# A change to a kernel

A Trainium2 kernel in Tile. Each change is traced through the code before it is run; then its result is given, and at the end why.

## The inputs

From the reference program:

~~~python
D_MODEL = 2048
BATCH = 1
SEQ = 256
DEPTH = 2
N_EVEN = (DEPTH + 1) // 2
N_ODD = DEPTH // 2
DN_ALPHA = (2.0 * DEPTH) ** 0.25
DN_BETA = (8.0 * DEPTH) ** -0.25
LN_EPS = 1e-5
CS_BLOCK = 128
POOL_WIDTH = D_MODEL // 2
POOL_WINDOWS = (2, 4, 8, 16)
POOL_GROUPS = len(POOL_WINDOWS)
POOL_GROUP_DIM = POOL_WIDTH // POOL_GROUPS
SB_HEADS = 8
SB_HEAD_DIM = (D_MODEL - POOL_WIDTH) // SB_HEADS
SB_WIDTH = SB_HEADS * SB_HEAD_DIM
SB_BLOCK = 128
EVEN_IN = POOL_WIDTH + 3 * SB_WIDTH
EVEN_MIX = POOL_WIDTH + SB_WIDTH
SGU_WIDTH = D_MODEL
SGU_GROUPS = 8
SGU_GROUP_DIM = SGU_WIDTH // SGU_GROUPS
SGU_CHUNK = 128
ODD_IN = 2 * SGU_WIDTH
FFN_DIM = 5632
N_EXPERTS = 8
TOP_K = 2
EXPERT_DIM = 1408
kernel_name = 'hybrid_pool_stickbreak_sgu_moe_deepnorm'
_first_inputs = setup_inputs
_narrow_inputs = setup_inputs
~~~

The reference program's inputs, by name, type and shape:

~~~text
x: float32 [1, 256, 2048]
even_w_in: float32 [1, 2048, 4096]
even_pool_w: float32 [1, 4, 256, 256]
even_pool_scale: float32 [1, 1024]
even_w_out: float32 [1, 2048, 2048]
even_ln1_g: float32 [1, 2048]
even_ln1_b: float32 [1, 2048]
even_ffn_w_gu: float32 [1, 2048, 11264]
even_ffn_w_down: float32 [1, 5632, 2048]
even_ln2_g: float32 [1, 2048]
even_ln2_b: float32 [1, 2048]
odd_w_in: float32 [1, 2048, 4096]
odd_sgu_ln_g: float32 [1, 2048]
odd_sgu_ln_b: float32 [1, 2048]
odd_sgu_w: float32 [1, 8, 128, 128]
odd_sgu_b: float32 [1, 8, 128]
odd_w_out: float32 [1, 2048, 2048]
odd_ln1_g: float32 [1, 2048]
odd_ln1_b: float32 [1, 2048]
odd_router: float32 [1, 2048, 8]
odd_moe_w_gu: float32 [1, 8, 2048, 2816]
odd_moe_w_down: float32 [1, 8, 1408, 2048]
odd_ln2_g: float32 [1, 2048]
odd_ln2_b: float32 [1, 2048]
~~~

## The kernel

This version passes the check below. Parts that the changes do not touch are left out, as marked.

~~~python
import math
from contextlib import ExitStack
import numpy as np
import concourse.bass as bass
import concourse.tile as tile
from concourse import mybir
F32 = mybir.dt.float32
F32R = mybir.dt.float32r
BF16 = mybir.dt.bfloat16
I32 = mybir.dt.int32
AF = mybir.ActivationFunctionType
ALU = mybir.AluOpType
AX = mybir.AxisListType
P = 128
D = 2048
KC = D // P
NT = 2
CB = 512
NCB = D // CB
WINDOWS = (2, 4, 8, 16)
NEXP = 8
FF_BLOCKS = 5632 // CB
EXP_W = (512, 512, 384)
EXP_KC = 1408 // P
ALPHA = 4.0 ** 0.25
EPS = 1e-5
RSQRT_MAGIC = float(0x5F3759DF)
C_IDENT = 0
C_NSUF = 128
C_NONE = 256
C_NEG = 384
C_LT = 512
C_ONE = 640
C_IOTA1 = 768
C_IOTA8 = 896
C_MAIN = 904
C_BAND = C_MAIN
C_ALL = C_BAND + 4 * 384
def make_consts():
    c = np.zeros((P, C_ALL), np.float32)
    i = np.arange(P)
    c[:, C_IDENT:C_IDENT + P] = np.eye(P)
    c[:, C_NSUF:C_NSUF + P] = np.where(i[:, None] >= i[None, :], -1.0, 0.0)
    c[:, C_NONE:C_NONE + P] = -1.0
    c[:, C_NEG:C_NEG + P] = np.where(i[:, None] >= i[None, :], -1e30, 0.0)
    c[:, C_LT:C_LT + P] = i[:, None] < i[None, :]
    c[:, C_ONE:C_ONE + P] = 1.0
    c[:, C_IOTA1:C_IOTA1 + P] = i[None, :] + 1
    c[:, C_IOTA8:C_IOTA8 + NEXP] = np.arange(NEXP)[None, :] - NEXP
    pos = np.arange(2 * P)
    for g, w in enumerate(WINDOWS):
# ... lines 52 to 59 left out
class Trunk:
    def __init__(self, ctx, tc, i, out):
        self.ctx, self.tc, self.nc, self.i, self.out = ctx, tc, tc.nc, i, out
    def pool(self, name, bufs=1, side=None, space=None):
        kw = {} if space is None else {"space": space}
        return self.tc.tile_pool(name=name, bufs=bufs, side=side, **kw)
    def acc(self):
        return self.pacc.tile([P, CB], F32, tag="acc", name="acc")
    def ps(self):
# ... lines 69 to 98 stand in the diff
    def transpose4(self, src, n=4):
        ps = self.ps()
        for j in range(n):
            self.nc.tensor.transpose(ps[:, j * P:(j + 1) * P], src[:, j * P:(j + 1) * P], self.ident)
        return ps
    def load_gb(self, g, b, units=False):
        res = []
        for v in (g, b):
            if units:
                ts = [self.unit("gb", F32, [P, D // 2]) for _ in range(2)]
                for k, u in enumerate(ts):
                    self.nc.sync.dma_start(u, v[k * (D // 2):(k + 1) * (D // 2)].partition_broadcast(P))
                res.append([ts[n // 2][:, (n % 2) * CB:(n % 2 + 1) * CB] for n in range(NCB)])
            else:
                r = self.praw.tile([P, D], F32, tag="raw", name="gb")
                self.nc.sync.dma_start(r, v.partition_broadcast(P))
                res.append([r[:, n * CB:(n + 1) * CB] for n in range(NCB)])
        return res
    def stats_tile(self):
        return self.psm.tile([P, NCB, 6], F32, tag="stats", name="stats", bufs=4)
    def rstd(self, stats):
        nc, s = self.nc, self.psm
        mv = s.tile([P, 2], F32, tag="mv", name="mv", bufs=4)
        nc.vector.bn_aggr(mv, stats)
        v = s.tile([P, 1], F32, tag="lnv", name="lnv", bufs=4)
        y = s.tile([P, 1], F32, tag="lny", name="lny", bufs=4)
        q = s.tile([P, 1], F32, tag="lnq", name="lnq", bufs=4)
        nc.vector.tensor_scalar(v, mv[:, 1:2], EPS, None, ALU.add)
        nc.vector.tensor_scalar(y.bitcast(I32), v.bitcast(I32), -0.5, RSQRT_MAGIC, ALU.mult, ALU.add)
        for _ in range(3):
            nc.vector.scalar_tensor_tensor(q, y, v, y, ALU.mult, ALU.mult)
# ... lines 130 to 135 stand in the diff
        v.scalar_tensor_tensor(x if out is None else out, x, rstd, B, ALU.mult, ALU.add)
    def add_stats(self, t, n, acc, stats, first):
        nc = self.nc
        hs = self.h[t][:, n * CB:(n + 1) * CB]
        if first:
            nc.vector.scalar_tensor_tensor(hs, hs, ALPHA, acc, ALU.mult, ALU.add)
        else:
# ... lines 143 to 160 stand in the diff
            xh, xl = xT[t, k // 8]
            return xh[:, k % 8, :], xl[:, k % 8, :]
        return lhs
# ... lines 164 to 176 stand in the diff
            self.band = pa.tile([P, 4 * 384], F32, tag="band", name="band", bufs=1)
            self.poolw = pa.tile([P, 4, 2, 256], F32, tag="poolw", name="poolw", bufs=1)
            self.pscale = pa.tile([P, 8], F32, tag="pscale", name="pscale", bufs=1)
            self.negm = pa.tile([P, P], BF16, tag="negm", name="negm", bufs=1)
            self.identb = pa.tile([P, P], BF16, tag="identb", name="identb", bufs=1)
            nc.vector.tensor_copy(self.negm, self.c[:, C_NEG:C_NEG + P])
            nc.vector.tensor_copy(self.identb, self.ident)
            self.mixA = None
            self.mixP = None
# ... lines 186 to 194 stand in the diff
                    nc.sync.dma_start(self.pscale, i["even_pool_scale"])
                if n == 0:
                    for t in range(NT):
                        v[t] = self.unit("v", F32, [P, 1024])
                if 2 <= n < 6:
# ... lines 200 to 207 stand in the diff
                        tok = pa.tile([P, CB], F32, tag="tok", name="tok", bufs=2)
                        nc.scalar.mul(tok, acc, 1.0 / math.sqrt(P) if n % 2 == 0 else 1.0)
                        ps = self.transpose4(tok).rearrange("p (c t) -> p c t", c=4)
                        nc.vector.tensor_copy(qk[n][:, :, t * P:(t + 1) * P], ps)
                    else:
                        p = pa.tile([P, CB], F32, tag="p", name="p", bufs=3)
                        nc.scalar.copy(p, acc)
# ... lines 215 to 219 left out
        def mlhs(k, t):
# ... lines 221 to 223 left out
    def attention(self, half, qT, kT, v):
        nc, pa = self.nc, self.pa
        if self.mixA is None:
            self.mixA = {t: (self.unit("mAh"), self.unit("mAl")) for t in range(NT)}
        W = 3 * P
        for hl in range(4):
            head = half * 4 + hl
            Z = self.ps()
            mm = nc.tensor.matmul
            mm(Z[:, 0:256], kT[:, hl, 0:P], qT[:, hl, :], start=True, stop=False, skip_group_check=True)
            mm(Z[:, 256:W], kT[:, hl, P:], qT[:, hl, P:], start=False, stop=False, skip_group_check=True)
            mm(Z[:, 0:P], self.identb, self.negm, start=False, stop=False, skip_group_check=True)
            mm(Z[:, 256:W], self.identb, self.negm, start=False, stop=False, skip_group_check=True)
            L = pa.tile([P, W], F32, tag="attL", name="attL", bufs=2)
            nc.scalar.activation(L, Z[:, :W], AF.Abs)
            nc.scalar.activation(L, L, AF.Exp, scale=-1.0)
            nc.scalar.activation(L, L, AF.Ln, bias=1.0)
            nc.vector.scalar_tensor_tensor(L, Z[:, :W], 0.0, L, ALU.max, ALU.add)
            mm(Z[:, :W], self.c[:, C_NSUF:C_NSUF + P], L, start=False, stop=False, skip_group_check=True)
            mm(Z[:, P:256], self.c[:, C_NONE:C_NONE + P], L[:, 256:W], start=False, stop=True, skip_group_check=True)
            a = pa.tile([P, W], F32, tag="atta", name="atta", bufs=2)
            nc.scalar.activation(a, Z[:, :W], AF.Exp)
            O = self.ps()
            hs = slice(head * P, (head + 1) * P)
            mm(O[:, 0:256], v[0][:, hs], a[:, 0:256], start=True, stop=False, skip_group_check=True)
            mm(O[:, P:256], v[1][:, hs], a[:, 256:W], start=False, stop=True, skip_group_check=True)
            for t in range(NT):
                hi, lo = self.mixA[t]
                self.split_evac(O[:, t * P:(t + 1) * P], hi[:, head, :], lo[:, head, :])
    def pool_mixer(self, n, t):
        nc, pa = self.nc, self.pa
        mm = nc.tensor.matmul
        if self.mixP is None:
# ... lines 257 to 260 left out
        for gl in range(2):
            g = n * 2 + gl
            bo = g * 384
            ps = self.ps()
            for c in range(2):
                cs = slice(gl * 256 + c * P, gl * 256 + (c + 1) * P)
# ... lines 267 to 269 left out
                else:
                    mm(o, self.p[0][:, cs], self.band[:, bo + P:bo + 256], start=c == 0, stop=False,
                       skip_group_check=True)
                    mm(o, self.p[1][:, cs], self.band[:, bo + 256:bo + 384], start=False, stop=True,
                       skip_group_check=True)
# ... lines 275 to 281 left out
            for d in range(2):
# ... lines 283 to 286 left out
                nc.vector.scalar_tensor_tensor(lo[:, ch, :], ys, sc, hi[:, ch, :].bitcast(F32),
                                               ALU.mult, ALU.subtract)
    def out_proj(self, w, lhs, g, b):
        stats = [self.stats_tile() for _ in range(NT)]
        for n in range(NCB):
            groups = [(*self.load_split(w[n, kg], 4, CB), 4) for kg in range(4)]
            if n == NCB - 1:
                G, B = self.load_gb(g, b)
            for t in range(NT):
# ... lines 296 to 302 stand in the diff
        with self.pool("ffn", side="right") as pf:
            def gate_up(j):
                accs = {}
                hT = {}
                for u in range(2):
                    groups = [(*self.load_split(i["even_ffn_gu"][j, u, kg], 4, CB), 4) for kg in range(4)]
                    for t in range(NT):
                        accs[u, t] = self.block(groups, lhs, t)
                        if u == 1:
                            hT[t] = self.swiglu(pf, accs[0, t], accs[1, t], CB, 4, "f")
                return hT
            def down(j, hT, last):
                groups = [(*self.load_split(i["even_ffn_down"][j, n], 4, CB), 4) for n in range(NCB)]
                order = [(t, n) for t in range(NT) for n in range(NCB)] if last else \
                        [(t, n) for n in range(NCB) for t in range(NT)]
                G = B = None
                if last:
                    G, B = self.load_gb(i["even_ln2_g"], i["even_ln2_b"])
                for t, n in order:
                    acc = self.block([groups[n]], lambda k, t: (hT[t][0][:, k, :], hT[t][1][:, k, :]), t)
                    self.add_stats(t, n, acc, stats[t] if last else None, j == 0)
                return G, B
# ... lines 325 to 330 stand in the diff
            G, B = down(FF_BLOCKS - 1, prev, True)
        return stats, G, B
    def swiglu(self, pf, gate, up, w, nch, tag):
        nc = self.nc
        s = pf.tile([P, CB], F32, tag="silu", name="silu", bufs=2)
        nc.scalar.activation(s[:, :w], gate[:, :w], AF.Silu)
        nc.vector.tensor_tensor(s[:, :w], s[:, :w], up[:, :w], ALU.mult)
        ps = self.transpose4(s, nch)
        hi = pf.tile([P, 4, P], F32R, tag="hTh", name="hTh", bufs=4)
        lo = pf.tile([P, 4, P], F32R, tag="hTl", name="hTl", bufs=4)
# ... lines 341 to 347 stand in the diff
        with self.pool("sgu", side="right") as pg:
            wT = pg.tile([P, 8, P], F32, tag="sguw", name="sguw", bufs=1)
            bB = pg.tile([P, 8, P], F32, tag="sgub", name="sgub", bufs=1)
            v = {(t, hf): pg.tile([P, 1024], F32, tag="sguv", name="sguv", bufs=4)
                 for t in range(NT) for hf in range(2)}
            mT = {}
            stats = [self.stats_tile() for _ in range(NT)]
            G = B = None
            for n in range(8):
                groups = [(*self.load_split(i["odd_w_in"][n, kg], 4, CB), 4) for kg in range(4)]
                if n == 1:
                    nc.sync.dma_start(wT, i["odd_sgu_w"].rearrange("p (g t) -> p g t", g=8))
# ... lines 360 to 365 stand in the diff
                    acc = self.block(groups, lhs, t)
                    if n < 4:
                        vs = v[t, n // 2][:, (n % 2) * CB:(n % 2 + 1) * CB]
                        nc.scalar.activation(vs, acc, AF.Gelu_apprx_tanh)
                        nc.vector.bn_stats(stats[t][:, n, :], vs)
                        if n == 3:
                            mean, rstd = self.rstd(stats[t])
                            for q in range(4):
                                vs = v[t, q // 2][:, (q % 2) * CB:(q % 2 + 1) * CB]
                                self.ln_apply(vs, mean, rstd, G[q], B[q])
                                ps = self.ps()
# ... lines 377 to 381 left out
                                if q % 2 == 0:
                                    mT[t, q // 2] = self.unit("mT", F32)
                                nc.vector.tensor_tensor(
                                    mT[t, q // 2][:, (q % 2) * 4:(q % 2) * 4 + 4, :].rearrange(
                                        "p (g c) t -> p g c t", c=2),
                                    ps.rearrange("p (g c t) -> p g c t", g=2, c=2),
                                    bB[:, q * 2:q * 2 + 2, :].unsqueeze(2).to_broadcast([P, 2, 2, P]),
                                    ALU.add)
                    else:
                        q = n - 4
# ... lines 392 to 398 stand in the diff
                            mix[t, q // 2] = (self.unit("mxh"), self.unit("mxl"))
                        hi, lo = mix[t, q // 2]
                        self.split_evac(m, hi[:, cs, :], lo[:, cs, :])
        return self.lhs_of(mix)
    def moe(self, stats, G, B):
        nc, tc, i = self.nc, self.tc, self.i
        with self.pool("moe", side="right") as pm:
            self.pm = pm
            router = pm.tile([P, KC, NEXP], F32, tag="router", name="router", bufs=1)
            nc.sync.dma_start(router, i["odd_router"].rearrange("p (k e) -> p k e", k=KC))
# ... lines 409 to 421 stand in the diff
                    for j in range(4):
# ... lines 423 to 438 stand in the diff
                if t == 1:
                    mm(pp[:, :NEXP], self.c[:, C_ONE:C_ONE + P], sel[0], start=False, stop=True)
                pos1[t] = pm.tile([P, NEXP], F32, tag="pos1", name="pos1", bufs=2)
                nc.vector.scalar_tensor_tensor(pos1[t], pp[:, :NEXP], 1.0, sel[t], ALU.add, ALU.mult)
            cnt = self.ps()
            mm(cnt[:, :NEXP], self.c[:, C_ONE:C_ONE + P], sel[0], start=True, stop=False)
            mm(cnt[:, :NEXP], self.c[:, C_ONE:C_ONE + P], sel[1], start=False, stop=True)
# ... lines 446 to 492 stand in the diff
        def small(tag, w=NEXP):
            return s.tile([P, w], F32, tag=tag, name=tag, bufs=2)
        logits = small("logits")
        vec.tensor_copy(logits, lg[:, :NEXP])
        m8 = small("m8")
        vec.max(m8, logits)
        eq = small("eq")
        i8 = self.c[:, C_IOTA8:C_IOTA8 + NEXP]
# ... lines 501 to 515 left out
        vec.tensor_tensor(ex, m8[:, 1:2], m8[:, 0:1], ALU.subtract)
        nc.scalar.activation(ex, ex, AF.Exp)
        vec.tensor_scalar(w1, ex, 1.0, None, ALU.add)
        vec.reciprocal(w1, w1)
        vec.tensor_tensor(w2, ex, w1, ALU.mult)
        sel = small("sel")
        gates = small("gates")
        vec.tensor_tensor(sel, ohs[0], ohs[1], ALU.add)
# ... lines 524 to 570 stand in the diff
            for u in range(2):
                groups = []
                for kg in range(4):
                    if b < 2:
                        src = i["odd_moe_gu"][e, b * 2 + u, kg]
                    else:
                        src = i["odd_moe_gu2"][e, u, kg]
                    groups.append((*self.load_split(src, 4, w), 4))
# ... lines 579 to 587 stand in the diff
            groups = []
            for kg, kc in enumerate((4, 4, 3)):
                src = i["odd_moe_down"][e, n][:, kg * 4 * CB:kg * 4 * CB + kc * CB]
                groups.append((*self.load_split(src, kc, CB), kc))
            acc = self.block(groups, lhs, 0)
            yh = pm.tile([P, CB], F32R, tag="yh", name="yh", bufs=2)
            yl = pm.tile([P, CB], F32R, tag="yl", name="yl", bufs=2)
            nc.scalar.mul(yh, acc, gs)
            nc.vector.scalar_tensor_tensor(yl, acc, gs, yh.bitcast(F32), ALU.mult, ALU.subtract)
            for t in range(NT):
                ps = self.ps()
# ... lines 599 to 620 stand in the diff
        for t in range(NT):
            nc.sync.dma_start(self.h[t], i["x"][t * P:(t + 1) * P, :])
# ... lines 623 to 634 stand in the diff
    with ExitStack() as ctx:
        Trunk(ctx, tc, i, out).build()
def pack_cols(w, cols, kgroups, width):
    kc = w.shape[0] // (P * kgroups)
    v = np.stack([w[:, c:c + width] for c in cols])
    v = v.reshape(len(cols), kgroups, kc, P, width)
    return np.ascontiguousarray(v.transpose(0, 1, 3, 2, 4)).reshape(len(cols), kgroups, P, kc * width)
def layouts(x, even_w_in, even_pool_w, even_pool_scale, even_w_out, even_ln1_g, even_ln1_b,
            even_ffn_w_gu, even_ffn_w_down, even_ln2_g, even_ln2_b,
# ... lines 644 to 657 left out
    wo = pack_cols(even_w_out[0], range(0, D, CB), 4, CB)
    a["even_w_out"] = np.ascontiguousarray(wo[:, [2, 3, 0, 1]])
    for n, v in (("even_ln1_g", even_ln1_g), ("even_ln1_b", even_ln1_b), ("even_ln2_g", even_ln2_g),
                 ("even_ln2_b", even_ln2_b), ("odd_ln1_g", odd_ln1_g), ("odd_ln1_b", odd_ln1_b),
                 ("odd_ln2_g", odd_ln2_g), ("odd_ln2_b", odd_ln2_b),
                 ("odd_sgu_ln_g", odd_sgu_ln_g), ("odd_sgu_ln_b", odd_sgu_ln_b)):
        a[n] = np.ascontiguousarray(v[0])
    ff = FF_BLOCKS * CB
    cols = [c for j in range(FF_BLOCKS) for c in (j * CB, ff + j * CB)]
    a["even_ffn_gu"] = pack_cols(even_ffn_w_gu[0], cols, 4, CB).reshape(FF_BLOCKS, 2, 4, P, 4 * CB)
# ... lines 668 to 673 stand in the diff
    a["odd_router"] = np.ascontiguousarray(
        odd_router[0].reshape(KC, P, NEXP).transpose(1, 0, 2)).reshape(P, KC * NEXP)
    ed = EXP_KC * P
    gu = odd_moe_w_gu[0]
    a["odd_moe_gu"] = np.stack([pack_cols(gu[x], [0, ed, CB, ed + CB], 4, CB) for x in range(NEXP)])
    a["odd_moe_gu2"] = np.stack([pack_cols(gu[x], [2 * CB, ed + 2 * CB], 4, EXP_W[2]) for x in range(NEXP)])
    wd = odd_moe_w_down[0].reshape(NEXP, EXP_KC, P, NCB, CB)
    a["odd_moe_down"] = np.ascontiguousarray(wd.transpose(0, 3, 2, 1, 4)).reshape(NEXP, NCB, P, EXP_KC * CB)
# ... lines 682 to 696 left out
~~~

## The check

Each version is built for the chip and then run in the instruction-level simulator with its race detector on. The run must end, and the outputs must be finite and agree with the reference within bounds. A version can fail by a data race, a semaphore race, a deadlock, NaN or inf, wrong values, a read of memory that it has not written, or a refusal by the build. The simulator fills memory that was never written with NaN and refuses most reads of bytes that still belong to an earlier tile. Tile gives a tile its slot at its first write; tiles of one tag take their slots in the order in which the code first writes them, while other ready work may be reordered; a deadlock over slots is found when the kernel is built.

## Change 1, to the kernel above

~~~diff
--- before.py
+++ after.py
@@ -69,30 +69,38 @@
         return self.pps.tile([P, CB], F32, tag="ps", name="ps")
     def unit(self, name, dt=F32R, shape=None):
         return self.punit.tile(shape or [P, 8, P], dt, tag="unit", name=name)
-    def load_split(self, src, kc, w):
+    def load_split(self, src, kc, w, parts=1):
         nc = self.nc
         raw = self.praw.tile([P, kc, w], F32, tag="raw", name="raw")
-        nc.sync.dma_start(raw, src.rearrange("p (k n) -> p k n", k=kc))
         wh = self.pw.tile([P, kc, w], F32R, tag="wh", name="wh")
         wl = self.pw.tile([P, kc, w], F32R, tag="wl", name="wl")
-        nc.scalar.copy(wh, raw)
-        nc.vector.tensor_tensor(wl, raw, wh.bitcast(F32), ALU.subtract)
+        src = src.rearrange("p (k n) -> p k n", k=kc)
+        step = kc // parts
+        for q in range(0, kc, step):
+            qs = slice(q, q + step)
+            nc.sync.dma_start(raw[:, qs, :], src[:, qs, :])
+            nc.scalar.copy(wh[:, qs, :], raw[:, qs, :])
+            nc.vector.tensor_tensor(wl[:, qs, :], raw[:, qs, :], wh[:, qs, :].bitcast(F32), ALU.subtract)
         return wh, wl
     def mm3(self, acc, xh, xl, wh, wl, first, last):
         mm = self.nc.tensor.matmul
         mm(acc, xh, wh, start=first, stop=False)
         mm(acc, xh, wl, start=False, stop=False)
         mm(acc, xl, wh, start=False, stop=last)
+    def blocks(self, groups, lhs, tiles, w=CB):
+        accs = {t: self.acc() for t in tiles}
+        n = sum(g[2] for g in groups)
+        k0 = 0
+        for wh, wl, kc in groups:
+            for t in tiles:
+                for j in range(kc):
+                    k = k0 + j
+                    xh, xl = lhs(k, t)
+                    self.mm3(accs[t][:, :w], xh, xl, wh[:, j, :], wl[:, j, :], k == 0, k == n - 1)
+            k0 += kc
+        return accs
     def block(self, groups, lhs, t, w=CB):
-        acc = self.acc()
-        n = sum(g[2] for g in groups)
-        k = 0
-        for wh, wl, kc in groups:
-            for j in range(kc):
-                xh, xl = lhs(k, t)
-                self.mm3(acc[:, :w], xh, xl, wh[:, j, :], wl[:, j, :], k == 0, k == n - 1)
-                k += 1
-        return acc
+        return self.blocks(groups, lhs, [t], w)[t]
     def split_evac(self, src, hi, lo):
         self.nc.scalar.copy(hi, src)
         self.nc.vector.tensor_tensor(lo, src, hi.bitcast(F32), ALU.subtract)
@@ -130,6 +138,10 @@
             nc.vector.tensor_scalar(q, q, -0.5, 1.5, ALU.mult, ALU.add)
             nc.vector.tensor_tensor(y, y, q, ALU.mult)
         return mv[:, 0:1], y
+    def nmr(self, mean, rstd):
+        r = self.psm.tile([P, 1], F32, tag="nmr", name="nmr", bufs=4)
+        self.nc.vector.scalar_tensor_tensor(r, mean, -1.0, rstd, ALU.mult, ALU.mult)
+        return r
     def ln_apply(self, x, mean, rstd, G, B, out=None):
         v = self.nc.vector
         v.scalar_tensor_tensor(x, x, mean, G, ALU.subtract, ALU.mult)
@@ -143,18 +155,32 @@
             nc.vector.tensor_tensor(hs, hs, acc, ALU.add)
         if stats is not None:
             nc.vector.bn_stats(stats[:, n, :], hs)
-    def ln_to_lhs(self, t, stats, G, B, xT):
+    def ln_to_lhs(self, t, stats, which, xT):
+        nc = self.nc
         mean, rstd = self.rstd(stats)
+        gc, bc = self.lncols[:, 2 * which, :], self.lncols[:, 2 * which + 1, :]
         for half in range(2):
             xh = self.unit("xh")
             xl = self.unit("xl")
             for q in range(2):
                 n = half * 2 + q
                 hs = self.h[t][:, n * CB:(n + 1) * CB]
-                self.ln_apply(hs, mean, rstd, G[n], B[n])
+                nc.vector.tensor_scalar(hs, hs, mean, rstd, ALU.subtract, ALU.mult)
                 ps = self.transpose4(hs).rearrange("p (c t) -> p c t", c=4)
-                self.split_evac(ps, xh[:, q * 4:q * 4 + 4, :], xl[:, q * 4:q * 4 + 4, :])
+                f = self.pln.tile([P, 4, P], F32, tag="lnT", name="lnT")
+                for j in range(4):
+                    c = n * 4 + j
+                    nc.scalar.activation(f[:, j, :], ps[:, j, :], AF.Identity, bias=bc[:, c:c + 1],
+                                         scale=gc[:, c:c + 1])
+                self.split_evac(f, xh[:, q * 4:q * 4 + 4, :], xl[:, q * 4:q * 4 + 4, :])
             xT[t, half] = (xh, xl)
+    def finish_h(self, G, B):
+        v = self.nc.vector
+        for t in range(NT):
+            for n in range(NCB):
+                hs = self.h[t][:, n * CB:(n + 1) * CB]
+                v.tensor_tensor(hs, hs, G[n], ALU.mult)
+                v.tensor_tensor(hs, hs, B[n], ALU.add)
     @staticmethod
     def lhs_of(xT):
         def lhs(k, t):
@@ -164,13 +190,22 @@
     def even_mixer(self):
         nc, i = self.nc, self.i
         xT = {}
-        for t in range(NT):
-            for half in range(2):
-                xh, xl = self.unit("x0h"), self.unit("x0l")
-                raw = self.praw.tile([P, 8, P], F32, tag="raw", name="xraw")
-                nc.sync.dma_start(raw, i["xT"][t, half].rearrange("p (k n) -> p k n", k=8))
-                self.split_evac(raw, xh, xl)
-                xT[t, half] = (xh, xl)
+        first = []
+        def load_x(t, half):
+            xh, xl = self.unit("x0h"), self.unit("x0l")
+            raw = self.praw.tile([P, 8, P], F32, tag="raw", name="xraw")
+            nc.sync.dma_start(raw, i["xT"][t, half].rearrange("p (k n) -> p k n", k=8))
+            for q in range(2):
+                qs = slice(q * 4, q * 4 + 4)
+                self.split_evac(raw[:, qs, :], xh[:, qs, :], xl[:, qs, :])
+            xT[t, half] = (xh, xl)
+        for kg in range(4):
+            if kg % 2 == 0:
+                load_x(0, kg // 2)
+            first.append((*self.load_split(i["even_w_in"][0, kg], 4, CB, parts=2 if kg == 0 else 1), 4))
+            if kg % 2 == 0:
+                load_x(1, kg // 2)
+        self.load_consts()
         lhs = self.lhs_of(xT)
         with self.pool("att", side="right") as pa:
             self.pa = pa
@@ -186,9 +221,8 @@
             v = {}
             qk = {}
             for n in range(8):
-                groups = []
-                for kg in range(4):
-                    groups.append((*self.load_split(i["even_w_in"][n, kg], 4, CB), 4))
+                groups = first if n == 0 else [
+                    (*self.load_split(i["even_w_in"][n, kg], 4, CB), 4) for kg in range(4)]
                 if n == 2:
                     nc.sync.dma_start(self.band, i["consts"][:, C_BAND:C_ALL])
                     nc.sync.dma_start(self.poolw, i["even_pool_w"].rearrange("p (g c d) -> p g c d", g=4, c=2))
@@ -200,8 +234,9 @@
                     qk[n] = self.unit("qkT", F32, [P, 4, 2 * P])
                 if n == 6:
                     self.p = {}
+                both = self.blocks(groups, lhs, range(NT)) if n == 0 else None
                 for t in range(NT):
-                    acc = self.block(groups, lhs, t)
+                    acc = both[t] if n == 0 else self.block(groups, lhs, t)
                     if n < 2:
                         nc.scalar.copy(v[t][:, n * CB:(n + 1) * CB], acc)
                     elif n < 6:
@@ -296,7 +331,7 @@
                 acc = self.block(groups, lhs, t)
                 self.add_stats(t, n, acc, stats[t], True)
         return stats, G, B
-    def ffn(self, xT):
+    def ffn(self, xT, G, B):
         nc, i = self.nc, self.i
         lhs = self.lhs_of(xT)
         stats = [self.stats_tile() for _ in range(NT)]
@@ -325,6 +360,8 @@
             prev = None
             for j in range(FF_BLOCKS):
                 hT = gate_up(j)
+                if j == 0:
+                    self.finish_h(G, B)
                 if prev is not None:
                     down(j - 1, prev, False)
                 prev = hT
@@ -341,7 +378,7 @@
         pv = ps[:, :w].rearrange("p (c t) -> p c t", c=nch)
         self.split_evac(pv, hi[:, :nch, :], lo[:, :nch, :])
         return hi, lo
-    def sgu(self, xT):
+    def sgu(self, xT, G0, B0):
         nc, i = self.nc, self.i
         lhs = self.lhs_of(xT)
         mix = {}
@@ -360,6 +397,8 @@
                     nc.sync.dma_start(bB.rearrange("p g t -> p (g t)"), i["odd_sgu_b"].partition_broadcast(P))
                     nc.gpsimd.affine_select(wT, wT, pattern=[[0, 8], [1, P]], compare_op=ALU.is_ge, fill=0.0,
                                             base=0, channel_multiplier=-1)
+                if n == 1:
+                    self.finish_h(G0, B0)
                 if n == 3:
                     G, B = self.load_gb(i["odd_sgu_ln_g"], i["odd_sgu_ln_b"])
                 for t in range(NT):
@@ -392,7 +431,7 @@
                         u = pg.tile([P, CB], F32, tag="sguu", name="sguu", bufs=2)
                         nc.scalar.activation(u, acc, AF.Gelu_apprx_tanh)
                         ps = self.transpose4(u).rearrange("p (c t) -> p c t", c=4)
-                        m = pg.tile([P, 4, P], F32, tag="sgum", name="sgum", bufs=2)
+                        m = self.pln.tile([P, 4, P], F32, tag="lnT", name="sgum")
                         cs = slice((q % 2) * 4, (q % 2) * 4 + 4)
                         nc.vector.tensor_tensor(m, ps, mT[t, q // 2][:, cs, :], ALU.mult)
                         if q % 2 == 0:
@@ -409,13 +448,23 @@
             xtok = {}
             sel, pos1, gg = {}, {}, {}
             for t in range(NT):
+                gg[t] = pm.tile([P, 2 * P], F32R, tag="gg", name="gg", bufs=2)
+                nc.vector.tensor_copy(gg[t][:, :P], self.ident)
+                nc.gpsimd.memset(gg[t][:, P:].bitcast(F32), 0.0)
+            for t in range(NT):
                 mean, rstd = self.rstd(stats[t])
+                nmr = self.nmr(mean, rstd) if t else None
                 lg = self.acc()
                 for half in range(2):
                     xtok[t, half] = (self.unit("xth", shape=[P, 1024]), self.unit("xtl", shape=[P, 1024]))
                 for n in range(NCB):
                     hs = self.h[t][:, n * CB:(n + 1) * CB]
-                    self.ln_apply(hs, mean, rstd, G[n], B[n])
+                    if t:
+                        nc.scalar.activation(hs, hs, AF.Identity, bias=nmr, scale=rstd)
+                        nc.vector.tensor_tensor(hs, hs, G[n], ALU.mult)
+                        nc.vector.tensor_tensor(hs, hs, B[n], ALU.add)
+                    else:
+                        self.ln_apply(hs, mean, rstd, G[n], B[n])
                     ps = self.transpose4(hs)
                     rT = pm.tile([P, CB], F32, tag="silu", name="rT", bufs=2)
                     nc.scalar.copy(rT, ps)
@@ -423,16 +472,15 @@
                         k = n * 4 + j
                         nc.tensor.matmul(lg[:, :NEXP], rT[:, j * P:(j + 1) * P], router[:, k, :],
                                          start=k == 0, stop=k == KC - 1)
-                for n in range(NCB):
-                    hs = self.h[t][:, n * CB:(n + 1) * CB]
                     xh, xl = xtok[t, n // 2]
                     cs = slice((n % 2) * CB, (n % 2 + 1) * CB)
-                    self.split_evac(hs, xh[:, cs], xl[:, cs])
+                    nc.scalar.copy(xh[:, cs], hs)
+                    eng = nc.gpsimd if t and n < 3 else nc.vector
+                    eng.tensor_tensor(xl[:, cs], hs, xh[:, cs].bitcast(F32), ALU.subtract)
                 sel[t], gates = self.top2(lg)
-                gt = pm.tile([P, NEXP, 2], F32R, tag="gg", name="gg", bufs=2)
-                nc.scalar.copy(gt[:, :, 0], gates)
-                nc.vector.tensor_tensor(gt[:, :, 1], gates, gt[:, :, 0].bitcast(F32), ALU.subtract)
-                gg[t] = gt
+                gv = gg[t][:, P:P + 2 * NEXP].rearrange("p (e s) -> p e s", s=2)
+                nc.scalar.copy(gv[:, :, 0], gates)
+                nc.vector.tensor_tensor(gv[:, :, 1], gates, gv[:, :, 0].bitcast(F32), ALU.subtract)
                 pp = self.ps()
                 mm = nc.tensor.matmul
                 mm(pp[:, :NEXP], self.c[:, C_LT:C_LT + P], sel[t], start=True, stop=t == 0)
@@ -446,47 +494,49 @@
             most = pm.tile([P, 1], I32, tag="most", name="most", bufs=1)
             nc.vector.tensor_reduce(most, cnt[:, :NEXP], AX.X, ALU.max)
             fstats = [self.stats_tile() for _ in range(NT)]
-            gat = None
+            gat = self.gather(xtok, [pos1[t][:, 0:2] for t in range(NT)], gg, 0, 0)
             for e in range(NEXP):
-                if gat is None:
-                    gat = self.gather(xtok, [pos1[t][:, e:e + 1] for t in range(NT)],
-                                      [gg[t][:, e, :] for t in range(NT)], 0)
-                hT = self.expert_up(e, gat)
-                nxt = None
-                if e + 1 < NEXP:
-                    nxt = self.gather(xtok, [pos1[t][:, e + 1:e + 2] for t in range(NT)],
-                                      [gg[t][:, e + 1, :] for t in range(NT)], 0)
+                cur = gat
+                hT = self.expert_up(e, cur, e % 2)
+                if e % 2 and e + 1 < NEXP:
+                    gat = self.gather(xtok, [pos1[t][:, e + 1:e + 3] for t in range(NT)], gg, e + 1, 0)
                 if e == NEXP - 1:
                     G, B = self.load_gb(i["odd_ln2_g"], i["odd_ln2_b"], units=True)
-                self.expert_down(e, gat, hT, e == 0, fstats if e == NEXP - 1 else None)
-                gat = nxt
+                self.expert_down(e, cur, e % 2, hT, e == 0, fstats if e == NEXP - 1 else None)
             most_v = nc.values_load(most[0:1, 0:1], min_val=0, max_val=2 * P)
             with tc.If(most_v > P):
                 pr = pm.tile([P, NT, NEXP], F32, tag="pr", name="pr", bufs=1)
-                gr = pm.tile([P, NT, NEXP, 2], F32R, tag="gr", name="gr", bufs=1)
                 for t in range(NT):
                     nc.vector.tensor_copy(pr[:, t, :], pos1[t])
-                    nc.vector.tensor_copy(gr[:, t, :, :], gg[t].bitcast(F32))
-                with tc.For_i(0, NEXP, 1) as e:
-                    gat = self.gather(xtok, [pr[:, t, 0:1] for t in range(NT)],
-                                      [gr[:, t, 0, :] for t in range(NT)], P)
-                    hT = self.expert_up(e, gat)
-                    self.expert_down(e, gat, hT, False, None)
-                    pr2 = pm.tile([P, NT, NEXP], F32, tag="pr2", name="pr2", bufs=1)
-                    gr2 = pm.tile([P, NT, NEXP, 2], F32, tag="gr2", name="gr2", bufs=1)
-                    nc.vector.tensor_copy(pr2, pr)
-                    nc.vector.tensor_copy(gr2, gr.bitcast(F32))
-                    nc.vector.tensor_copy(pr[:, :, 0:NEXP - 1], pr2[:, :, 1:NEXP])
-                    nc.vector.tensor_copy(gr[:, :, 0:NEXP - 1, :], gr2[:, :, 1:NEXP, :])
+                with tc.For_i(0, NEXP, 2) as e:
+                    gat = self.gather(xtok, [pr[:, t, 0:2] for t in range(NT)], gg, 0, P)
+                    for p in range(2):
+                        hT = self.expert_up(e + p, gat, p)
+                        self.expert_down(e + p, gat, p, hT, False, None)
+                    sh = pm.tile([P, NT, 3 * NEXP], F32, tag="sh", name="sh", bufs=1)
+                    for t in range(NT):
+                        gv = gg[t][:, P:P + 2 * NEXP]
+                        nc.vector.tensor_copy(sh[:, t, :NEXP], pr[:, t, :])
+                        nc.vector.tensor_copy(sh[:, t, NEXP:], gv.bitcast(F32))
+                        nc.vector.tensor_copy(pr[:, t, 0:NEXP - 2], sh[:, t, 2:NEXP])
+                        nc.vector.tensor_copy(gv[:, 0:2 * NEXP - 4], sh[:, t, NEXP + 4:3 * NEXP])
                 for t in range(NT):
                     for n in range(NCB):
                         nc.vector.bn_stats(fstats[t][:, n, :], self.h[t][:, n * CB:(n + 1) * CB])
+            k = 0
             for t in range(NT):
                 mean, rstd = self.rstd(fstats[t])
+                nmr = self.nmr(mean, rstd)
                 for n in range(NCB):
                     hs = self.h[t][:, n * CB:(n + 1) * CB]
-                    self.ln_apply(hs, mean, rstd, G[n], B[n])
+                    if k % 3 == 2:
+                        self.ln_apply(hs, mean, rstd, G[n], B[n])
+                    else:
+                        nc.scalar.activation(hs, hs, AF.Identity, bias=nmr, scale=rstd)
+                        nc.vector.tensor_tensor(hs, hs, G[n], ALU.mult)
+                        nc.gpsimd.tensor_tensor(hs, hs, B[n], ALU.add)
                     nc.sync.dma_start(self.out[t * P:(t + 1) * P, n * CB:(n + 1) * CB], hs)
+                    k += 1
     def top2(self, lg):
         nc, s = self.nc, self.pm
         vec = nc.vector
@@ -524,47 +574,54 @@
         vec.tensor_scalar(gates, ohs[0], w1, None, ALU.mult)
         vec.scalar_tensor_tensor(gates, ohs[1], w2, gates, ALU.mult, ALU.add)
         return sel, gates
-    def gather(self, xtok, pos, gates, offset):
+    def gather(self, xtok, pos, gg, e, offset):
         nc, pm = self.nc, self.pm
         mm = nc.tensor.matmul
         Dt = []
         for t in range(NT):
-            d = pm.tile([P, P], F32R, tag="Dt", name="Dt", bufs=4)
-            if offset:
-                nc.vector.tensor_scalar(d, self.iota1, float(offset), pos[t], ALU.add, ALU.is_equal)
-            else:
-                nc.vector.tensor_scalar(d, self.iota1, pos[t], None, ALU.is_equal)
+            d = pm.tile([P, 2, P], F32R, tag="Dt", name="Dt", bufs=2)
+            for p in range(2):
+                if offset:
+                    nc.vector.tensor_scalar(d[:, p, :], self.iota1, float(offset), pos[t][:, p:p + 1],
+                                            ALU.add, ALU.is_equal)
+                else:
+                    nc.vector.tensor_scalar(d[:, p, :], self.iota1, pos[t][:, p:p + 1], None, ALU.is_equal)
             Dt.append(d)
-        ps = self.ps()
-        mm(ps[:, 0:P], Dt[0], self.identr, start=True, stop=True, skip_group_check=True)
-        mm(ps[:, P:256], Dt[1], self.identr, start=False, stop=True, skip_group_check=True)
-        for t in range(NT):
-            mm(ps[:, 256:258], Dt[t], gates[t], start=False, stop=t == 1, skip_group_check=True)
-        DT = pm.tile([P, NT, P], F32R, tag="DT", name="DT", bufs=2)
-        nc.scalar.copy(DT, ps[:, 0:256].rearrange("p (a b) -> p a b", a=2))
-        gs2 = pm.tile([P, 2], F32, tag="gs2", name="gs2", bufs=2)
-        gs = pm.tile([P, 1], F32, tag="gs", name="gs", bufs=2)
-        nc.vector.tensor_copy(gs2, ps[:, 256:258])
-        nc.vector.tensor_tensor(gs, gs2[:, 0:1], gs2[:, 1:2], ALU.add)
         xe = {}
-        for half in range(2):
+        for q in range(4):
             for part in range(2):
-                u = self.unit("xe")
-                for q in range(2):
+                u = self.unit("xe", shape=[P, 4, 2 * P])
+                for r in range(2):
                     ps = self.ps()
-                    for j in range(4):
-                        o = ps[:, j * P:(j + 1) * P]
-                        cs = slice((q * 4 + j) * P, (q * 4 + j + 1) * P)
+                    for j in range(2):
+                        o = ps[:, j * 256:(j + 1) * 256]
+                        c = q * 4 + r * 2 + j
+                        cs = slice((c % 8) * P, (c % 8 + 1) * P)
                         for t in range(NT):
-                            mm(o, xtok[t, half][part][:, cs], Dt[t], start=t == 0, stop=t == 1)
-                    nc.scalar.copy(u[:, q * 4:q * 4 + 4, :], ps.rearrange("p (c t) -> p c t", c=4))
-                xe[half, part] = u
-        return xe, DT, gs
-    def expert_up(self, e, gat):
+                            mm(o, xtok[t, c // 8][part][:, cs], Dt[t].rearrange("p a b -> p (a b)"),
+                               start=j == 0 and t == 0, stop=t == 1, skip_group_check=True)
+                    nc.scalar.copy(u[:, r * 2:r * 2 + 2, :], ps.rearrange("p (c t) -> p c t", c=2))
+                xe[q, part] = u
+        DTs, gss = [], []
+        for p in range(2):
+            ps = self.ps()
+            for t in range(NT):
+                mm(ps[:, t * 256:(t + 1) * 256], Dt[t][:, p, :], gg[t], start=t == 0, stop=True,
+                   skip_group_check=True)
+            DT = pm.tile([P, NT, P], F32R, tag="DT", name="DT", bufs=4)
+            pv = ps.rearrange("p (a b) -> p a b", a=2)
+            nc.scalar.copy(DT, pv[:, :, 0:P])
+            gs = pm.tile([P, 1], F32, tag="gs", name="gs", bufs=4)
+            nc.vector.tensor_reduce(gs, pv[:, :, P + 2 * (e + p):P + 2 * (e + p) + 2], AX.XY, ALU.add)
+            DTs.append(DT)
+            gss.append(gs)
+        return xe, DTs, gss
+    def expert_up(self, e, gat, p):
         i, pm = self.i, self.pm
         xe = gat[0]
         def lhs(k, t):
-            return xe[k // 8, 0][:, k % 8, :], xe[k // 8, 1][:, k % 8, :]
+            ts = slice(p * P, (p + 1) * P)
+            return xe[k // 4, 0][:, k % 4, ts], xe[k // 4, 1][:, k % 4, ts]
         hT = []
         for b, w in enumerate(EXP_W):
             accs = []
@@ -579,9 +636,9 @@
                 accs.append(self.block(groups, lhs, 0, w))
             hT.append(self.swiglu(pm, accs[0], accs[1], w, w // P, "m"))
         return hT
-    def expert_down(self, e, gat, hT, first, stats):
+    def expert_down(self, e, gat, p, hT, first, stats):
         nc, i, pm = self.nc, self.i, self.pm
-        _, DT, gs = gat
+        DT, gs = gat[1][p], gat[2][p]
         def lhs(k, t):
             return hT[k // 4][0][:, k % 4, :], hT[k // 4][1][:, k % 4, :]
         for n in range(NCB):
@@ -599,22 +656,26 @@
                 nc.tensor.matmul(ps, DT[:, t, :], yh, start=True, stop=False)
                 nc.tensor.matmul(ps, DT[:, t, :], yl, start=False, stop=True)
                 self.add_stats(t, n, ps, None if stats is None else stats[t], first)
+    def load_consts(self):
+        nc, i = self.nc, self.i
+        nc.sync.dma_start(self.c, i["consts"][:, 0:C_MAIN])
+        nc.sync.dma_start(self.lncols, i["ln_cols"].rearrange("p (a c) -> p a c", a=4))
     def build(self):
         nc, ctx, i = self.nc, self.ctx, self.i
         e = ctx.enter_context
         pc = e(self.pool("const"))
         self.psm = e(self.pool("small"))
+        self.pln = e(self.pool("ln", 2))
         self.praw = e(self.pool("raw", 4))
         self.pw = e(self.pool("w", 4))
         self.punit = e(self.pool("units", 18))
         self.pacc = e(self.pool("acc", 4, space=bass.MemoryType.PSUM))
         self.pps = e(self.pool("ps", 4, space=bass.MemoryType.PSUM))
         self.c = pc.tile([P, C_MAIN], F32, tag="c", name="c")
-        self.identr = pc.tile([P, P], F32R, tag="identr", name="identr")
-        nc.sync.dma_start(self.c, i["consts"][:, 0:C_MAIN])
+        self.lncols = pc.tile([P, 4, KC], F32, tag="lncols", name="lncols")
         self.ident = self.c[:, C_IDENT:C_IDENT + P]
         self.iota1 = self.c[:, C_IOTA1:C_IOTA1 + P]
-        nc.vector.tensor_copy(self.identr, self.ident)
+        nc.scalar.preload_act_table_set("natural_log_exp_and_others")
         mlhs = self.even_mixer()
         ph = e(self.pool("h", side="right"))
         self.h = [ph.tile([P, D], F32, tag=f"h{t}", name=f"h{t}") for t in range(NT)]
@@ -623,12 +684,12 @@
         stats, G, B = self.out_proj(i["even_w_out"], mlhs, i["even_ln1_g"], i["even_ln1_b"])
         xT = {}
         for t in range(NT):
-            self.ln_to_lhs(t, stats[t], G, B, xT)
-        stats, G, B = self.ffn(xT)
+            self.ln_to_lhs(t, stats[t], 0, xT)
+        stats, G, B = self.ffn(xT, G, B)
         xT = {}
         for t in range(NT):
-            self.ln_to_lhs(t, stats[t], G, B, xT)
-        mlhs = self.sgu(xT)
+            self.ln_to_lhs(t, stats[t], 1, xT)
+        mlhs = self.sgu(xT, G, B)
         stats, G, B = self.out_proj(i["odd_w_out"], mlhs, i["odd_ln1_g"], i["odd_ln1_b"])
         self.moe(stats, G, B)
 def trunk_kernel(tc, i, out):
@@ -668,6 +729,8 @@
     wd = even_ffn_w_down[0].reshape(FF_BLOCKS, 4, P, NCB, CB)
     a["even_ffn_down"] = np.ascontiguousarray(wd.transpose(0, 3, 2, 1, 4)).reshape(FF_BLOCKS, NCB, P, 4 * CB)
     a["odd_w_in"] = pack_cols(odd_w_in[0], [2048, 2560, 3072, 3584, 0, 512, 1024, 1536], 4, CB)
+    a["ln_cols"] = np.ascontiguousarray(np.stack(
+        [v[0].reshape(KC, P).T for v in (even_ln1_g, even_ln1_b, even_ln2_g, even_ln2_b)], axis=1)).reshape(P, 4 * KC)
     a["odd_sgu_w"] = np.ascontiguousarray(odd_sgu_w[0].transpose(2, 0, 1)).reshape(P, 8 * P)
     a["odd_sgu_b"] = np.ascontiguousarray(odd_sgu_b[0].reshape(8 * P))
     a["odd_w_out"] = pack_cols(odd_w_out[0], range(0, D, CB), 4, CB)
~~~

### Trace

1. The diff, hunk by hunk.
- `load_split` gains `parts`; tags `raw`, `wh`, `wl` keep their shapes. `blocks` accumulates several row tiles together in tag `acc`.
- `nmr` adds a [P,1] tag with 4 bufs. `ln_to_lhs` normalises, transposes, and applies gain and bias from `lncols` into a new tag `lnT`. `finish_h` applies G and B to `h` later.
- `even_mixer` interleaves x and weight loads, then calls `load_consts`. `ffn` and `sgu` take G and B; `sgum` moves to `lnT`.
- `moe`: `gg` becomes [P,256] with 2 bufs, some work moves to ScalarE and GpSimd, experts are gathered in pairs, and the overflow loop steps by 2.
- `gather`: `Dt` becomes [P,2,P] with 2 bufs, `xe` becomes eight units of [P,4,256], `DT` and `gs` get 4 bufs. `expert_up` and `expert_down` take `p`.
- `build` adds pool `ln` with 2 bufs and `lncols`, drops `identr`, and preloads an activation table. `layouts` adds `ln_cols`.

2. `load_split` with `parts=2`: kc=4, step=2, so q=0 and 2, slices 0:2 and 2:4. Every slice of `raw`, `wh` and `wl` is written. With parts=1 there is one slice 0:4. For kc=3, step=3 gives one slice 0:3. Coverage is complete.

3. `blocks` with tiles 0 and 1: does either group lose its start flag? The two accumulators are separate [P,512] F32 tiles of 2 KiB, one bank each, and k==0 starts each while k==15 stops each. The Trainium skill's PSUM page says `first_mm` clears only its own bank, so interleaved groups do not disturb one another.

4. First loads: `x0h`/`x0l` use 2 units for each of four calls, 8 in all. The `first` list holds 4 `wh` and 4 `wl`, exactly the 4 slots of each tag. Raw tiles total 8 over 4 slots, each released by its split. Nothing waits on a later reader here. `self.c` is written by `load_consts` before the `negm` copy reads it, and `lncols` is written there too. `identr` has no remaining reader among the printed lines.

5. `ln_to_lhs`: which column holds the gain? `np.stack(..., axis=1)` gives [P,4,16], so row a=2*which is the gain and the next is the bias. Column c=n*4+j is feature chunk c, and its partition is the feature after transposition. This matches the [P,1] `scale` and `bias`. `finish_h(G, B)` follows `gate_up(0)` and precedes the first `down`, so `h` gets its affine before any residual add. In `sgu`, G0 and B0 occupy two `raw` slots during n=0 and n=1 loading; the other two slots cycle, and `finish_h` at n==1 releases them. The pair for n==3 comes later.

6. Paired `gather`: each PSUM bank takes two 256-column outputs. `start=j == 0 and t == 0` clears once; j=1, t=0 then finds clear bits and overwrites, and t=1 adds. The `gg` product writes 0:256 with start and 256:512 without, so that bank is consistent. For gate sums, `pv[:, :, P + 2*(e+p):+2]` has shape [P,2,2], reduced over XY: hi and lo over both row tiles. At e=6, p=1, the offset is 128+14, inside the 16 used columns. The values look right.

7. Unit slots in the main loop: `xtok` holds 2x2x2=8. A gather holds 4x2=8, making 16 of 18. At odd e the next gather follows `expert_up(e)`, which is the last reader of the old eight, so they are released in turn. At e=7 `load_gb(units=True)` takes 4 after `expert_up(7)`: 8+4=12.

8. Unit slots in the overflow branch: `gather(xtok, ..., gg, 0, P)` inside `tc.For_i(0, NEXP, 2)` needs 8 again. G and B (4 units) are still read by the final normalisation, and `xtok` (8) is read again on the next trip. All eight `xe` are needed together, because `expert_up` rereads xe[0..3] for every block. That is 8+4+8=20 against `self.pool("units", 18)`. Before, `xe` took 4 and the total was 16. The slots cannot be found whatever value `most` has at run time, because the branch is always built. This is a certain slot deadlock if scheduling reaches it.

9. Space is tight, so bytes per partition are added for the moment when `moe` is open.
- Left side: `c` 3616, `lncols` 256, `ln` 2x2048=4096, `raw` 4x8192=32768, `wh`+`wl` 65536, units 18x4096=73728: 180000.
- `h` 2x8192=16384: 196384.
- moe: router 512, silu 4096, gg 2048, Dt 2048, DT 4x1024=4096, yh+yl 8192, hTh+hTl 16384: 37376.
- Total: 233760, before the small statistics tiles, `pos1`, `sh` and the top2 tiles.

10. Which limit applies? The Trainium skill's SBUF page gives 224 KiB active, 229376 bytes, and about 208 KiB after DMA scratch. The former version sums the same way: left 176160 with `identr`, h 16384, large moe tiles 33408, giving 225952. Its small tiles bring about 228200. That fits 229376 but not 208 KiB, so the full 16 KiB of scratch is evidently not deducted here; as an upper bound, the physical 229376 remains. The new total exceeds even that by 4384 bytes before small tiles, about 6600 with them. The growth is `ln` 4096, `gg` 1920 and `DT` 2048; moving `sgum` helps only the sgu phase, where 28672+196384 plus small tiles still fits.

11. Remaining places. In the overflow loop, `sh` copies 8 `pr` values and 16 gate values, then shifts by 2 and by 4; sources `sh[2:8]` and `sh[12:24]` match destinations of 6 and 12. GpSimd operands `xl`, `hs` and `B[n]` are all SBUF, so its lack of PSUM access is respected. The name `preload_act_table_set` is not explained on any printed line; the Trainium skill does not say.

12. Weighing: two faults are certain on every schedule. The `moe` pool does not fit beside the left pools and `h`, a refusal for lack of space. The overflow gather wants 20 units of 18, a slot deadlock at build. A pool's space has to be placed before the instructions inside it are given slots, and the starved gather is late in that same pool, so the space refusal should be met first. The forecast is a build refusal, with the slot deadlock as the close second.

Verdict before the run: the build refuses it (chance of passing: 4 in 100).

### Result

The version was refused by the build.

~~~text
ValueError: Not enough space for pool "moe" with 37.65625 kb per partition, max_allocated=0 in MemoryType.SB. There was 30.0625 kb per partition left
  Pool allocated at kernel.py:444
  line 757, in kernel: nc = build_nc({n: v.shape for n, v in a.items()})
  line 752, in build_nc: trunk_kernel(tc, i, out)
  line 696, in trunk_kernel: with ExitStack() as ctx:
~~~

## Trying a fix

Steps 9 and 10 found the refusal: pool "moe" asks for 37.65625 kb where 30.0625 kb is left, 7776 bytes short. Step 8's 20 units against 18 still stand behind it. A repair must free those bytes, and two units, without enlarging a pool.

~~~diff
--- before.py
+++ after.py
@@ -374,6 +374,7 @@
         nc.vector.tensor_tensor(s[:, :w], s[:, :w], up[:, :w], ALU.mult)
         ps = self.transpose4(s, nch)
-        hi = pf.tile([P, 4, P], F32R, tag="hTh", name="hTh", bufs=4)
-        lo = pf.tile([P, 4, P], F32R, tag="hTl", name="hTl", bufs=4)
+        bufs = 4 if tag == "f" else 3
+        hi = pf.tile([P, 4, P], F32R, tag="hTh", name="hTh", bufs=bufs)
+        lo = pf.tile([P, 4, P], F32R, tag="hTl", name="hTl", bufs=bufs)
         pv = ps[:, :w].rearrange("p (c t) -> p c t", c=nch)
         self.split_evac(pv, hi[:, :nch, :], lo[:, :nch, :])
@@ -501,6 +502,4 @@
                 if e % 2 and e + 1 < NEXP:
                     gat = self.gather(xtok, [pos1[t][:, e + 1:e + 3] for t in range(NT)], gg, e + 1, 0)
-                if e == NEXP - 1:
-                    G, B = self.load_gb(i["odd_ln2_g"], i["odd_ln2_b"], units=True)
                 self.expert_down(e, cur, e % 2, hT, e == 0, fstats if e == NEXP - 1 else None)
             most_v = nc.values_load(most[0:1, 0:1], min_val=0, max_val=2 * P)
@@ -524,4 +523,5 @@
                     for n in range(NCB):
                         nc.vector.bn_stats(fstats[t][:, n, :], self.h[t][:, n * CB:(n + 1) * CB])
+            G, B = self.load_gb(i["odd_ln2_g"], i["odd_ln2_b"], units=True)
             k = 0
             for t in range(NT):
@@ -666,5 +666,4 @@
         pc = e(self.pool("const"))
         self.psm = e(self.pool("small"))
-        self.pln = e(self.pool("ln", 2))
         self.praw = e(self.pool("raw", 4))
         self.pw = e(self.pool("w", 4))
@@ -683,12 +682,13 @@
             nc.sync.dma_start(self.h[t], i["x"][t * P:(t + 1) * P, :])
         stats, G, B = self.out_proj(i["even_w_out"], mlhs, i["even_ln1_g"], i["even_ln1_b"])
-        xT = {}
-        for t in range(NT):
-            self.ln_to_lhs(t, stats[t], 0, xT)
-        stats, G, B = self.ffn(xT, G, B)
-        xT = {}
-        for t in range(NT):
-            self.ln_to_lhs(t, stats[t], 1, xT)
-        mlhs = self.sgu(xT, G, B)
+        with self.pool("ln", 2, side="right") as self.pln:
+            xT = {}
+            for t in range(NT):
+                self.ln_to_lhs(t, stats[t], 0, xT)
+            stats, G, B = self.ffn(xT, G, B)
+            xT = {}
+            for t in range(NT):
+                self.ln_to_lhs(t, stats[t], 1, xT)
+            mlhs = self.sgu(xT, G, B)
         stats, G, B = self.out_proj(i["odd_w_out"], mlhs, i["odd_ln1_g"], i["odd_ln1_b"])
         self.moe(stats, G, B)
~~~

Closing `ln` before `moe` frees 4096 bytes, and three `hTh`/`hTl` slots save 4096 more: 8192 against 7776, a margin of 416. An expert holds three hidden tiles, all read before the next expert writes; the FFN keeps four. Loading G and B after the branch leaves 8 + 8 = 16 units in the overflow loop. The risks are a fault first seen by slot allocation or simulation, such as the `gg` padding written as F32 or the reordered loads. Chance of passing: 77 in 100.

The patched version passed the check.

The run confirms that the freed bytes suffice and that the build finds slots for all tiles; it was in the simulator, not on a chip. It tests no hunk alone and does not show that 20 units would have deadlocked. For the check the patch cures the fault. "must free ... two units, without enlarging a pool" is too strong: a larger `units` pool could also serve, if its bytes came from elsewhere. Given up are the fourth `hTh`/`hTl` slots in `moe` and loading G and B during the last expert.

## Why change 1 failed

A pool's tiles must fit in the SBUF bytes that the other open pools leave; the build's own message states this rule. A pool that `build` enters and never closes is charged to every later phase, and `moe` is the fullest. The earlier kernel was protected by having no `ln` pool, `gg` at 128 bytes and `DT` at 2048.

On a chip. The build refuses this version, so no program exists and nothing reaches a chip.

The trace in hindsight. Steps 9 and 10 decided it: the large tiles of `moe` were summed to 37376, and the message's total leaves 1184 for small ones.

Step 10's "about 6600 with them" is counted from 229376; the shortfall is 7776. Its "the physical 229376 remains" was inferred; the message gives only what was left.

Step 12 guessed that space is placed before slots. The first result shows only that the space refusal was reported. Step 8's count, 8+4+8=20 units against 18, was never reported as a deadlock. In the patched version `load_gb` follows the `If`, so the count does not arise. Step 11 left `preload_act_table_set` open; the patch keeps that call, and the patched version passes.

To carry over. When a change adds a pool that stays open, or raises `bufs` or tile sizes, in a kernel already near the SBUF limit, sum every open pool in bytes at the fullest phase, here `moe`.
